# A change to a kernel

A Trainium2 kernel in raw Bass. Each change is traced through the code before it is run; then its result is given, and at the end why.

## The inputs

From the reference program:

~~~python
D_MODEL = 2048
BATCH = 1
SEQ = 512
DEPTH = 1
N_MIXERS = 4
HEAD_DIM = 128
N_HEADS = D_MODEL // HEAD_DIM
D_FF = 4 * D_MODEL
EPS = 1e-6
NEG = -1e30
BIG = 1e4
CONV_WIDTH = 3
NSA_KV_GROUPS = 4
NSA_HPG = N_HEADS // NSA_KV_GROUPS
CMP_LEN = 32
CMP_STRIDE = 16
SEL_LEN = 64
SEL_TOPK = 16
WINDOW = 512
Q_BLOCK = 128
SEL_Q_CHUNK = 64
POOL_WINDOWS = (2, 4, 8, 16)
POOL_GROUP = D_MODEL // len(POOL_WINDOWS)
NSA_IN_WIDTH = N_HEADS * HEAD_DIM + 6 * NSA_KV_GROUPS * HEAD_DIM + 3 * N_HEADS
kernel_name = 'hybrid_interleaved_conv_nsa_pool_stickbreak'
_drawn_inputs = setup_inputs
def setup_inputs(seed: int = 0) -> dict:
    key = jax.random.key(seed)
    ks = iter(jax.random.split(key, 32))
    f32 = jnp.float32
    D, dh, L = D_MODEL, HEAD_DIM, CMP_LEN
    nA, nB, nC, nD = (_n_layers_of(kd) for kd in range(N_MIXERS))
    def nrm(shape, fan_in, mult=1.0):
        return jax.random.normal(next(ks), shape, f32) * (mult * fan_in ** -0.5)
    def gain(shape):
        return 1.0 + 0.05 * jax.random.normal(next(ks), shape, f32)
    return {
        'x': jax.random.normal(next(ks), (BATCH, SEQ, D), f32),
        'mix_norm': gain((DEPTH, D)),
        'mlp_norm': gain((DEPTH, D)),
        'mlp_w1': nrm((DEPTH, D, D_FF), D),
        'mlp_w2': nrm((DEPTH, D_FF, D), D_FF),
        'conv_w_in': nrm((nA, D, 3 * D), D),
        'conv_w': nrm((nA, CONV_WIDTH, D), CONV_WIDTH),
        'conv_w_out': nrm((nA, D, D), D),
        'nsa_w_in': nrm((nB, D, NSA_IN_WIDTH), D),
        'nsa_q_gain': gain((nB, dh)),
        'nsa_k_gain': gain((nB, 3, dh)),
        'nsa_cmp_pos': 0.5 * jax.random.normal(next(ks), (nB, 2, L, dh), f32),
        'nsa_cmp_w1': nrm((nB, 2, L * dh, dh), L * dh),
        'nsa_cmp_w2': nrm((nB, 2, dh, dh), dh),
        'nsa_w_out': nrm((nB, N_HEADS * dh, D), N_HEADS * dh),
        'pool_w': nrm((nC, len(POOL_WINDOWS), POOL_GROUP, POOL_GROUP), POOL_GROUP),
        'pool_scale': gain((nC, D)),
        'sb_w_in': nrm((nD, D, 3 * N_HEADS * dh), D),
        'sb_q_gain': gain((nD, dh)),
        'sb_k_gain': gain((nD, dh)),
        'sb_w_out': nrm((nD, N_HEADS * dh, D), N_HEADS * dh),
    }
def setup_inputs(seed=0):
    import zlib
    import numpy as np
    out = dict(_drawn_inputs(seed))
    spreads = {}
    factors = {}
    for name, (base, spread) in spreads.items():
        noise = np.random.default_rng([zlib.crc32(name.encode()), seed]).standard_normal(out[name].shape)
        drawn = base * np.exp(spread * noise) if base else spread * noise
        out[name] = jnp.asarray(drawn.astype(out[name].dtype))
    for name, factor in factors.items():
        out[name] = (out[name] * factor).astype(out[name].dtype)
    return out
~~~

## The kernel

This version passes the check below. Parts that the changes do not touch are left out, as marked.

~~~python
from contextlib import ExitStack
import concourse.bass as bass
from concourse import mybir
P = 128
F32 = mybir.dt.float32
F32R = mybir.dt.float32r
U16 = mybir.dt.uint16
ALU = mybir.AluOpType
ACT = mybir.ActivationFunctionType
EPS = 1e-6
BW = 512
NT = BW // P
RING = 4
WARM = 18
HALF = 256
STAGES = 5
L11, S1, S2, L12, S3, S4, L22 = range(7)
NPROD = 7
PRODUCTS = range(NPROD)
R11, R12, R22, R21 = range(4)
T1, T2, T3, T4 = 1, 2, 3, 4
RAW_OF = (R11, R11, R11, R21, R12, R22, R21)
SLOTS = 2 * NPROD
PLAIN_TURNS, PLAIN_SLOTS = 2, 8
L21 = 7
PLAIN_RAWS = (R11, R12, R21, R22)
PLAIN_LEFTS = {R11: (L11, L21), R12: (L11, L21), R21: (L12, L22), R22: (L12, L22)}
PLAIN_BANK = {(0, 0): 0, (1, 0): 2, (0, 1): 3, (1, 1): 1}
def first_slot(v):
    return PLAIN_SLOTS * min(v, PLAIN_TURNS) + SLOTS * max(v - PLAIN_TURNS, 0)
def slot_of(j):
    return 2 * j
def pair_added(q):
    return 12 * (q - 1)
def pair_copied(q):
    return 5 * (q - 1)
ROTATE = (S1, S2, S3, S4, L22)
GATED, GATE, MIXED, UP = range(4)
KINDS = (GATED, GATED, GATE, GATED, GATED, GATE, MIXED, MIXED) + (UP,) * 8
GATED_BLOCK = {0: 0, 1: 2, 3: 1, 4: 3}
Z0, Z1, MIX0, UP0 = 2, 5, 6, 8
NQP = len(KINDS)
V_OUT, V_UP, V_DOWN = 2 * MIX0, 2 * UP0, 2 * NQP
TURNS = [0]
for _kind in KINDS:
    TURNS.append(TURNS[-1] + (2 if _kind == GATED else 4))
def by_transfer(q):
    return 2 if KINDS[q] == GATED else int(KINDS[q] == UP and q < NQP - 1)
TURNED, TRANSFERS = [0], [0]
# ... lines 50 to 52 left out
RECTIFIED = [8 * sum(k in (GATE, UP) for k in KINDS[:q]) for q in range(NQP + 1)]
FORMED_U = [4 * sum(k == GATED for k in KINDS[:q]) for q in range(NQP + 1)]
DIRECT_OF = {Z1: 2, MIX0 + 1: 3}
SET_PAIRS = [Z0, MIX0] + list(range(UP0, NQP))
SPILL_SET = {q: n for n, q in enumerate(SET_PAIRS)}
DIRECT_TURN = {0: 0, 1: 1, V_OUT + 1: 2, V_UP + 1: 3}
SPILLS = (L11, L22, L12, S1, S3, S2, S4)
FORMED = {3: 1, 4: 2, 5: 3, 6: 4}
SPLIT_AT = {(0, 4): 0, (0, 6): 1, (0, 8): 2, (0, 10): 3, (0, 12): 4, (1, 0): 5, (1, 3): 6}
FORM_AT = {(0, 9): (0, 1), (0, 12): (2,), (1, 1): (3,)}
LATE = {(0, 9): 0, (1, 5): 1, (1, 12): 2, (2, 12): 3, (3, 5): 4, (3, 12): 5, (4, 12): 6}
LATE_FORM = {(2, 5): (0, 1), (3, 9): (2,), (4, 5): (3,)}
DIRECT_SPLIT, DIRECT_FORM = {}, {}
for _d, _v in ((2, V_OUT), (3, V_UP)):
    DIRECT_SPLIT.update({(_v, 8): (_d, L11), (_v, 9): (_d, S1), (_v, 11): (_d, S2), (_v, 12): (_d, L12),
                         (_v, 13): (_d, S3), (_v + 1, 1): (_d, S4), (_v + 1, 3): (_d, L22)})
    DIRECT_FORM.update({(_v, 8): (_d, (0,)), (_v, 10): (_d, (1,)), (_v, 11): (_d, (2,)), (_v, 12): (_d, (3,))})
DIRECT_ORDER = [(0, L12), (0, L22), (0, S3), (1, L11), (1, L21), (0, S1), (0, S2), (0, S4), (1, L12), (1, L22), (1, S3),
                (1, S1), (1, S2), (1, S4)] + [(d, j) for d in (2, 3) for j in PRODUCTS]
def direct_done(d, j):
    return DIRECT_ORDER.index((d, j)) + 1
FORM_COUNT = {0: {S1: 1, S3: 2, S2: 3, S4: 4}, 1: {S1: 1, S3: 2, S2: 3, S4: 4},
              2: {S1: 1, S2: 2, S3: 3, S4: 4}, 3: {S1: 1, S2: 2, S3: 3, S4: 4}}
def shared(v):
    return (S2, L12, S3, S4, L22) if v < V_UP else (S2, S3, S4, L22)
def chunk(v):
    return v % 2 ^ v // 2 % 2
STAY = (L11, S1)
def spilled_of(c):
    return [n for n in PRODUCTS if c != 1 or SPILLS[n] not in STAY]
def loaded(v):
    if v == V_UP:
        return tuple(j for j in PRODUCTS if j not in STAY)
    if v >= V_DOWN or v == V_OUT:
        return PRODUCTS
    return () if v in DIRECT_TURN or chunk(v) == chunk(v - 1) else shared(v)
def loads(v, j):
    return sum(j in loaded(w) for w in range(v + 1))
def t3_by_transfer(v):
    return PLAIN_TURNS <= v < V_OUT + 2 or V_UP <= v < V_DOWN
KEPT = (5, 5, 0, 4)
NORM_X, NORM_M = 6, 14
def conv_mlp_layer(nc, xt, x, x_blocks, turns, cols_dram, out, FF):
    D, S = xt.shape
    CW = 3
    DT = D // P
    NQ = D // BW
    NC = FF // (2 * BW)
    NP = NQ // 2
    NV = V_DOWN + NC * NP
    NSETS = len(SET_PAIRS)
    assert S == BW and DT == 16 and NQ == 4 and NC == NQP - UP0 and turns.shape[0] == 4 * NV
    xt_v = xt.rearrange("(k p) t -> p k t", p=P)
    x_v = x.rearrange("(j p) f -> p j f", p=P)
    out_v = out.rearrange("(j p) f -> p j f", p=P)
    spill = nc.dram_tensor("spill", (NSETS, NPROD, 2, P, NT, HALF), F32).ap()
    act_kept = nc.dram_tensor("act_kept", (4, NPROD, 2, P, NT, HALF), F32).ap()
    mixed = nc.dram_tensor("mixed", (2, NQ, P, 2, BW), F32).ap()
    KB = 1024
    base = 17 * KB
    ACTS1, RAW, RING_AT, ACTS2 = base, base + 56 * KB, base + 88 * KB, base + 120 * KB
    SUMS = ACTS2 + 32 * KB + (CW - 1) * NT * 4
    QUADS, STAGE = SUMS + 16 * KB, SUMS + 32 * KB
    MISC = STAGE + 4 * STAGES * KB
    with ExitStack() as ctx:
        def at(name, where, shape, dt=F32):
            return nc.alloc_sbuf_tensor_at(name, shape, dt, offset=where)
        def sem(name):
            return ctx.enter_context(nc.semaphore(name))
        acts1 = [at(f"act{j}", ACTS1 + 8 * KB * j, [P, 2, NT, HALF], F32R) for j in PRODUCTS]
        acts2 = {j: at(f"act2_{j}", ACTS2 + 8 * KB * n, [P, 2, NT, HALF], F32R) for n, j in enumerate((L11, S1, L12, S3))}
        raw = at("raw", RAW, [P, 4, NT, BW])
        ring = [at(f"ring{i}", RING_AT + 8 * KB * i, [P, 2, 2, BW], F32R) for i in range(RING)]
        q_s1, q_s2, q_s3, q_s4 = (at(f"sum{n}", SUMS + 4 * KB * n, [P, 2, BW]) for n in range(4))
        quads1 = at("quads1", QUADS, [P, 2, NT, HALF])
        quads2 = at("quads2", QUADS + 8 * KB, [P, 2, NT, HALF])
        stage = [at(f"stage{i}", STAGE + 4 * KB * i, [P, NT, HALF], F32R) for i in range(STAGES)]
        q_first = [at("sum_first_mix", ACTS2 + 16 * KB, [P, 2, BW]), at("sum_first", QUADS + 8 * KB, [P, 2, BW])]
        q_l22 = [at("sum_l22_mix", ACTS2 + 20 * KB, [P, 2, BW]), at("sum_l22", QUADS + 4 * KB, [P, 2, BW])]
        u_pad = at("u_pad", ACTS2 + 24 * KB, [P, NT, CW - 1 + S])
        planes = [at(f"planes{i}", where, [P, 2, 2 * BW], U16) for i, where in enumerate((STAGE + 4 * KB, ACTS2 + 24 * KB))]
        planes_t = [at(f"planes_t{i}", where, [P, 4 * NT, P], U16) for i, where in enumerate((STAGE + 8 * KB, ACTS2 + 28 * KB))]
        x_tok = [at("x_tok0", QUADS, [P, D]), at("x_tok1", QUADS + 8 * KB, [P, D]),
                 at("x_tok2", ACTS2 + 16 * KB, [P, D]), at("x_tok3", ACTS2 + 24 * KB, [P, D])]
        later1 = at("later1", STAGE + 4 * KB, [P, 2, NT, HALF])
        later2 = at("later2", STAGE + 12 * KB, [P, 2, NT, HALF])
        direct_s = at("direct_s", STAGE, [P, NT, HALF])
        DOWN = {"x11": ACTS2, "x21": ACTS2 + 8 * KB, "x22": ACTS2 + 16 * KB, "x12": ACTS2 + 24 * KB}
        x11, x21, x22, x12 = (at(n, DOWN[n], [P, NP, 2, BW]) for n in ("x11", "x21", "x22", "x12"))
        sum_s1 = [at("sum_s1_0", SUMS + 4 * KB, [P, 2, BW]), at("sum_s1_1", SUMS + 8 * KB, [P, 2, BW])]
        sum_s2 = [at("sum_s2_0", SUMS, [P, 2, BW]), at("sum_s2_1", SUMS + 12 * KB, [P, 2, BW])]
        quad = {"L11": quads1[:, 0], "L21": quads1[:, 1], "L12": quads2[:, 0], "L22": quads2[:, 1]}
        later = {"L11": later1[:, 0], "L21": later1[:, 1], "L12": later2[:, 0], "L22": later2[:, 1]}
        eye = at("eye", MISC, [P, P])
        cols = at("cols", MISC + 512, [P, (2 + CW) * DT])
        ones = at("ones", MISC + 832, [P, P])
        junk = at("junk", MISC + 832, [P, BW], mybir.dt.bfloat16)
        NORM = MISC + 832 + KB
        part, part2 = at("part", NORM, [P, NT]), at("part2", NORM + 32, [P, 4, NT])
        var_t, root_t, rstd_x, rstd_sq, rstd_m = (at(n, NORM + 96 + 32 * i, [P, NT]) for i, n in enumerate(
            ("var_t", "root_t", "rstd_x", "rstd_sq", "rstd_m")))
        pairs = [ctx.enter_context(nc.psum_tensor(f"pair{i}", [P, 2, BW], F32)) for i in range(NT)]
# ... lines 155 to 171 left out
        root_ready = sem("root_ready")
        pad_ready = sem("pad_ready")
        u_formed = sem("u_formed")
        y_first = sem("y_first")
        y_step = sem("y_step")
        act_formed = sem("act_formed")
        act_hi_ready = sem("act_hi_ready")
        act_lo_ready = sem("act_lo_ready")
        act_out = sem("act_out")
        first_copied = sem("first_copied")
        copied = sem("copied")
        added = sem("added")
        x_added = {q: sem(f"x_added{q}") for q in ("11", "12", "21", "22")}
        rectified = sem("rectified")
        quad_turned = sem("quad_turned")
        quad_ready = sem("quad_ready")
        z_formed = sem("z_formed")
        planes_out = sem("planes_out")
        planes_in = sem("planes_in")
        merged = sem("merged")
        stage_hi = sem("stage_hi")
        stage_lo = sem("stage_lo")
        spilled = [sem(f"spilled{i}") for i in range(STAGES)]
        mixed_out = [sem(f"mixed_out{m}") for m in range(4)]
        mixed_in = {q: sem(f"mixed_in{q}") for q in ("11", "12", "21", "22")}
        raw_turn_in = [sem(f"raw_turn_in{i}") for i in range(4)]
        act_in = [sem(f"act_in{j}") for j in PRODUCTS]
        t_formed = sem("t_formed")
        t3_in = [sem("t3_in0"), sem("t3_in1")]
        hi_ready = sem("hi_ready")
        lo_ready = sem("lo_ready")
        used = sem("used")
        taken = sem("taken")
        seeded = sem("seeded")
        summed = sem("summed")
        stored = sem("stored")
        MIX, MLP, TAPS = 0, DT, 2 * DT
        FINISHED = (6, 9, 11, 12)
        def formed(v, t):
            before = sum(3 if t3_by_transfer(w) else 4 for w in range(PLAIN_TURNS, v))
            return 2 * (before + ({T1: 1, T2: 2, T4: 3}[t] if t3_by_transfer(v) else t))
        def t3_added(v):
            return 16 * sum(t3_by_transfer(w) for w in range(v + 1))
        def staged(n):
            return 2 * sum(len(spilled_of(c)) for c in range(n))
        def stage_uses(n, i):
            return (staged(n) + STAGES - 1 - i) // STAGES
        def stage_use(c, n):
            return staged(c) + 2 * spilled_of(c).index(n)
        def spills_done(eng, n):
            for i in range(STAGES):
                eng.wait_ge(spilled[i], 16 * stage_uses(n + 1, i))
        def product_done(eng, v, j):
            eng.wait_ge(used, first_slot(v) + slot_of(j) + 2)
        def act_place(v, j):
            if v >= V_DOWN or j in shared(v):
                return acts1[j]
            if j == L21:
                return (acts1, acts2)[chunk(v)][S1]
            second = chunk(v) if v < V_UP or j not in STAY else 1 - chunk(v)
            return acts2[j] if second else acts1[j]
        def direct_quads(d):
            return later if d == 1 else quad
        def direct_value(d, j):
            if j in (S1, S2):
                return direct_s[:]
            return direct_quads(d)[{L11: "L11", L21: "L21", L12: "L12", S3: "L21", S4: "L12", L22: "L22"}[j]]
        def quads_there(eng, d, names, turned):
            if d == 0:
                for n in names:
                    eng.wait_ge(x_scaled[n], NT)
            elif d == 1:
                eng.wait_ge(later_scaled, 2 * NT)
            else:
                eng.wait_ge(quad_ready, TURNS[(Z1, MIX0 + 1)[d - 2]] + turned)
        def quads_free(eng, q):
            if q == MIX0:
                eng.wait_ge(act_lo_ready, 3 * NPROD)
            elif q == UP0:
                eng.wait_ge(act_lo_ready, 4 * NPROD)
            elif q in (3, 4):
                eng.wait_ge(stage_lo, NPROD)
            elif q > MIX0:
                eng.wait_ge(stage_lo, NPROD * (SPILL_SET[q - 1] + 1))
        def raw_of(v, s):
            return PLAIN_RAWS[s // 2] if v < PLAIN_TURNS else RAW_OF[s // 2]
        def sums_of(q):
            late = q >= UP0
            return q_first[late], q_s1, q_s2, q_s3, q_s4, q_l22[late]
        def read_out(eng, n):
            v, i = n // 5, n % 5
            if v >= V_DOWN:
                eng.wait_ge(taken, n - 5 * V_DOWN + 1)
            elif v % 2:
                eng.wait_ge(added, pair_added(v // 2) + (2, 3, 8, 11, 12)[i])
            else:
                eng.wait_ge(copied, pair_copied(v // 2) + i + 1)
        HOLDS = {L11: "L11", S1: "L22", S2: "L22", L12: "L12", S3: "L21", S4: "L12", L22: "L22"}
        block = ctx.enter_context(nc.Block())
        @block.sync
        def _(sp):
            def load_raw(v, r):
                sp.dma_start(raw[:, r, :, :], turns[4 * v + r]).then_inc(raw_turn_in[r], 16)
            def load_x(place, k, half, on):
                sp.dma_start(place, xt_v[:, k:k + NT, HALF * half:HALF * (half + 1)]).then_inc(on, 16)
            def load_tokens(t):
                sp.dma_start(x_tok[t][:], x_v[:, t, :]).then_inc(x_tok_in[t], 16)
            def load_act(v, j):
                if v >= V_DOWN:
                    source = spill[2 + (v - V_DOWN) % NC, j]
                elif v < V_OUT:
                    source = act_kept[chunk(v), j]
                elif chunk(v):
                    source = act_kept[3, j]
                else:
                    source = spill[int(v >= V_UP), j]
                for half in range(2):
                    sp.dma_start(acts1[j][:, half].bitcast(F32), source[half]).then_inc(act_in[j], 16)
            def load_mixed(q, place):
                t, f = int(q[0]) - 1, int(q[1]) - 1
                for p in range(NP):
                    sp.dma_start(place[:, p], mixed[t, 2 * p + f]).then_inc(mixed_in[q], 16)
            def store(p, t, f, place):
                o = slice(BW * (2 * p + f), BW * (2 * p + f + 1))
                sp.dma_start(out_v[:, 2 * t:2 * t + 2, o], place).then_inc(stored, 16)
            def stores(p):
                u = NC * p + NC - 1
                sp.wait_ge(summed, 8 * p + 3)
                store(p, 0, 0, x11[:, p])
                sp.wait_ge(summed, 8 * p + 7)
                store(p, 1, 1, sum_s1[p][:])
                sp.wait_ge(taken, 5 * u + 4)
                store(p, 0, 1, x12[:, p])
                if p < NP - 1:
                    sp.wait_ge(taken, 5 * u + 5)
                    store(p, 1, 0, x21[:, p])
                    return
                for i in range(2):
                    sp.wait_ge(taken, 5 * u + 5 + i)
                    o = slice(BW * 2 * p, BW * (2 * p + 1))
                    sp.dma_start(out_v[:, 2 + i, o], x21[:, p, i]).then_inc(stored, 16)
            sp.dma_start(quad["L11"][:, 0:2], xt_v[:, 0:2, 0:HALF]).then_inc(first_x_in, 16)
            for k in range(2):
                sp.dma_start(raw[:, R11, k, :], turns[R11, :, k]).then_inc(first_raw_in[k], 16)
            load_x(quad["L21"], 0, 1, x_in["L21"])
            sp.dma_start(raw[:, R11, 2:4, :], turns[R11, :, 2:4]).then_inc(raw_turn_in[R11], 16)
            sp.dma_start(quad["L11"][:, 2:4], xt_v[:, 2:4, 0:HALF]).then_inc(x_in["L11"], 16)
            load_raw(0, R12)
            load_x(quad["L12"], DT // 2, 0, x_in["L12"])
            load_x(quad["L22"], DT // 2, 1, x_in["L22"])
            load_raw(0, R21)
            load_raw(0, R22)
            for half in range(2):
                load_x(later1[:, half], NT, half, later_in[0])
            for half in range(2):
                load_x(later2[:, half], DT // 2 + NT, half, later_in[1])
            for t in (2, 3):
                load_tokens(t)
            for v in range(PLAIN_TURNS):
                for n, r in enumerate(PLAIN_RAWS):
                    sp.wait_ge(lo_ready, first_slot(v) + 2 * n + 2)
                    load_raw(v + 1, r)
                    if v == 1 and r == R11:
                        sp.wait_ge(act_lo_ready, direct_done(0, S4))
                        for t in (0, 1):
                            load_tokens(t)
            for v in range(PLAIN_TURNS, NV - 1):
                if v % 2 == 0 and v <= V_DOWN and by_transfer(v // 2 - 1):
                    q = v // 2 - 1
                    for n in range(TRANSFERS[q], TRANSFERS[q + 1]):
                        sp.wait_ge(planes_out, 2 * n + 2)
                        sp.dma_start_transpose(planes_t[KINDS[q] == UP][:], planes[KINDS[q] == UP][:].rearrange(
                            "p z e -> p (z e)")).then_inc(planes_in, 16)
                after = v + 1
                if after in (V_OUT, V_UP) or after >= V_DOWN:
                    spills_done(sp, 2 + (after - V_DOWN) % NC if after >= V_DOWN else int(after == V_UP))
                if after == V_DOWN:
                    for m in range(4):
                        sp.wait_ge(mixed_out[m], 16 * NP)
                for j, r in enumerate((None, R11, R12, R22, R21, None, None)):
                    if after in (3, V_UP + 3) and j == loaded(after)[0]:
                        sp.wait_ge(act_out, 16 * 2 * sum(KEPT[:{3: 2, V_UP + 3: 4}[after]]))
                    if j in loaded(after):
                        product_done(sp, v, j)
                        load_act(after, j)
                    if r == R11:
                        sp.wait_ge(t_formed, formed(v, T4))
                        load_raw(after, r)
                    elif r is not None:
                        sp.wait_ge(lo_ready, first_slot(v) + {R12: 10, R22: 12, R21: 14}[r])
                        load_raw(after, r)
                    if after == V_DOWN and j in (L11, S1, L12, S3):
                        product_done(sp, v, j)
                        if j == S3:
                            sp.wait_ge(quad_ready, TURNS[NQP - 1])
                        if j != L11:
                            q, place = {S1: ("21", x21), L12: ("22", x22), S3: ("12", x12)}[j]
# ... lines 369 to 373 left out
            stores(NP - 1)
            sp.wait_ge(stored, 16 * (4 * NP + 1))
        @block.gpsimd
        def _(pool):
# ... lines 378 to 381 left out
            def keep_act(d, *which):
                for j in which:
                    pool.wait_ge(act_lo_ready, direct_done(d, j))
                    for half in range(2):
                        pool.dma_start(act_kept[d, j, half], acts1[j][:, half].bitcast(F32)).then_inc(act_out, 16)
            def put_spill(c, n):
                if n not in spilled_of(c):
                    return
                for half in range(2):
                    w = stage_use(c, n) + half
                    pool.wait_ge((stage_hi, stage_lo)[half], NPROD * c + n + 1)
                    pool.dma_start(spill[c, SPILLS[n], half], stage[w % STAGES][:].bitcast(F32)).then_inc(
                        spilled[w % STAGES], 16)
            def put_spills(v):
                for (odd, _), n in SPLIT_AT.items():
                    if odd == v % 2 and v // 2 - 1 in SPILL_SET:
                        put_spill(SPILL_SET[v // 2 - 1], n)
            def add_t3(v):
                pool.wait_ge(t_formed, formed(v, T1))
                for half in range(2):
                    k = slice(2 * half, 2 * half + 2)
                    pool.dma_start(raw[:, R12, k], turns[4 * v + R22, :, k], accum_op=ALU.add).then_inc(t3_in[half], 16)
            def add_x(q, name, place):
                t, f = int(name[0]) - 1, int(name[1]) - 1
                pool.dma_start(place[:], x_blocks[t, q - MIX0 + 2 * f], accum_op=ALU.add).then_inc(x_added[name], 16)
            def put_mixed(q, m):
                first, s1, _, _, s4, l22 = sums_of(q)
                place, t, f = ((first, 0, 0), (s1, 1, 1), (s4, 0, 1), (l22, 1, 0))[m]
                pool.wait_ge(added, pair_added(q) + FINISHED[m])
                pool.dma_start(mixed[t, q - MIX0 + 2 * f], place[:]).then_inc(mixed_out[m], 16)
# ... lines 412 to 444 left out
        def _(act):
            def split_lead_hi(name, k):
                act.wait_ge(first_x_in if name == "L11" and k < 2 else x_in[name], 16)
                place = act_place(0, {"L11": L11, "L21": L21}[name])
                nc.scalar.activation(place[:, 0, k, :], quad[name][:, k, :], ACT.Copy,
                                     scale=cols[:, MIX + k:MIX + k + 1]).then_inc(lead_hi[name], 1)
            def split_first_hi(k):
                act.wait_ge(first_raw_in[k], 16)
                nc.scalar.activation(ring[0][:, 0, k, :], raw[:, R11, k, :], ACT.Copy).then_inc((first_hi, hi_ready)[k], 1)
            def copy_plain(n):
                act.wait_ge(used, 2 * PLAIN_SLOTS - (2 if n < 2 else 0))
                if n < 2:
                    act.wait_ge(squared, 1)
                o = sums_of(0)[(0, 5, 4, 1)[n]]
                nc.scalar.activation(o[:], pairs[(0, 2, 3, 1)[n]][:], ACT.Copy).then_inc(plain_copied, 1)
            def scale_later(n):
                act.wait_ge(later_in[n], 32)
                for i in range(NT):
                    k = MIX + NT + n * DT // 2 + i
                    o = (later1, later2)[n][:, :, i, :]
                    nc.scalar.activation(o, o, ACT.Copy, scale=cols[:, k:k + 1]).then_inc(later_scaled, 1)
            def square_tokens(t):
                act.wait_ge(x_tok_in[t], 16)
                nc.scalar.activation(x_tok[t][:], x_tok[t][:], ACT.Square, accum_out=part[:, t:t + 1]).then_inc(squared, 1)
            def root_of(step):
                act.wait_ge(norm_step, step)
                nc.scalar.activation(root_t[:], var_t[:], ACT.Sqrt).then_inc(root_ready, 1)
            def direct_hi(d, j):
# ... lines 473 to 484 left out
                elif d > 1:
                    product_done(act, v - 2 if d == 3 and j in STAY else v - 3, j)
                    if d == 3 and j in (L12, S3):
                        act.wait_ge(quad_turned, TURNED[UP0])
                        for m in (0, 3):
                            act.wait_ge(mixed_out[m], 16 * NP)
                nc.scalar.activation(act_place(v, j)[:, 0], direct_value(d, j), ACT.Copy).then_inc(act_hi_ready, 1)
            def split_turn_hi(v, s):
                g = first_slot(v) + s
# ... lines 494 to 506 left out
                nc.scalar.activation(ring[g % RING][:, 0], raw[:, raw_of(v, s), 2 * (s % 2):2 * (s % 2) + 2, :],
                                     ACT.Copy).then_inc(hi_ready, 1)
            def place_read(q, m):
                if KINDS[q] == GATED:
                    act.wait_ge(u_formed, FORMED_U[q] + (2, 4, 2, 4)[m])
                else:
                    act.wait_ge(quad_turned, TURNED[q] + m + 1)
                if KINDS[q] == MIXED:
                    act.wait_ge(mixed_out[m], 16 * (q - MIX0 + 1))
            def copy_product(q, i):
                v = 2 * q
                product_done(act, v, ROTATE[i])
                if i == 4 and q == UP0:
                    act.wait_ge(act_lo_ready, direct_done(3, S3))
                elif i == 4 and q > UP0:
                    act.wait_ge(stage_lo, NPROD * SPILL_SET[q - 1] + SPILLS.index(S3) + 1)
                elif q > 0 and i in (0, 3, 4):
                    place_read(q - 1, {0: 1, 3: 2, 4: 3}[i])
                elif q > 1:
                    act.wait_ge(added, pair_added(q - 1) + {1: 7, 2: 10}[i])
                nc.scalar.activation(sums_of(q)[1 + i][:], pairs[2 + (5 * v + i) % 2][:], ACT.Copy).then_inc(copied, 1)
            def copy_first(q):
                product_done(act, 2 * q + 1, L11)
                if q == UP0:
                    act.wait_ge(act_lo_ready, direct_done(3, S4))
                elif q > UP0:
                    act.wait_ge(stage_lo, NPROD * (SPILL_SET[q - 1] + 1))
                elif q > 0:
                    place_read(q - 1, 0)
                nc.scalar.activation(sums_of(q)[0][:], pairs[0][:], ACT.Copy).then_inc(first_copied, 1)
            def scale_tokens(q, m):
                first, s1, _, _, s4, l22 = sums_of(q)
                o, t = ((first, 0), (s1, 1), (s4, 0), (l22, 1))[m]
                act.wait_ge(added, pair_added(q) + FINISHED[m])
                act.wait_ge(norm_step, NORM_X if KINDS[q] == GATE else NORM_M)
                rstd = rstd_x if KINDS[q] == GATE else rstd_m
                for i in range(2):
                    nc.scalar.activation(o[:, i, :], o[:, i, :], ACT.Copy if KINDS[q] == GATE else ACT.Relu,
                                         scale=rstd[:, 2 * t + i:2 * t + i + 1]).then_inc(rectified, 1)
            def square_quad(q, m):
                act.wait_ge(quad_turned, TURNED[q] + m + 1)
                quads_free(act, q)
                nc.scalar.activation(quad[("L11", "L22", "L12", "L21")[m]].rearrange("p a t -> p (a t)"),
                                     pairs[1][:].rearrange("p a t -> p (a t)"), ACT.Square).then_inc(quad_ready, 1)
            def put_planes(q, m):
                if KINDS[q] == GATED:
                    act.wait_ge(u_formed, FORMED_U[q] + 2 * (m + 1))
                    act.wait_ge(act_formed, 8)
                    act.wait_ge(act_lo_ready, direct_done(1, S3))
                    if q > Z0:
                        for i in (1, 2):
                            act.wait_ge(spilled[i], 16 * stage_uses(1, i))
                else:
                    act.wait_ge(rectified, RECTIFIED[q] + 2 * m + 2)
                first, _, _, _, _, l22 = sums_of(q)
                held = first if KINDS[q] == GATED and m == 0 else l22
                words = held[:].bitcast(U16).rearrange("p t (b c z) -> p z b t c", c=P, z=2)
                for z in range(2):
                    nc.scalar.activation(planes[KINDS[q] == UP][:, z].rearrange("p (b t c) -> p b t c", b=NT, t=2),
                                         words[:, z], ACT.Copy).then_inc(planes_out, 1)
            def turned_words(q, z):
                return planes_t[KINDS[q] == UP][:, 2 * NT * z:2 * NT * (z + 1)]
            def square_planes(q):
                act.wait_ge(planes_in, 16 * (TRANSFERS[q] + 1))
                quads_free(act, q)
                o = quad["L21"]
                words = o.bitcast(U16).rearrange("p a (t z) -> p z (a t)", z=2)
                for z in range(2):
                    nc.scalar.activation(words[:, z], turned_words(q, z).rearrange("p a t -> p (a t)"),
                                         ACT.Copy).then_inc(merged, 1)
                act.wait_ge(merged, 2 * (q - UP0 + 1))
                o = o.rearrange("p a t -> p (a t)")
                nc.scalar.activation(o, o, ACT.Square).then_inc(quad_ready, 1)
            def by_channels():
                return pairs[1][:].rearrange("p a (b t) -> p (a b) t", b=2)
            def take_u(q, half):
                act.wait_ge(planes_in, 16 * (TRANSFERS[q] + half + 1))
                act.wait_ge(y_step, 2 * FORMED_U[q])
                act.wait_ge(pad_ready, 1)
                first = 2 * (CW - 1 + HALF * half)
                words = u_pad[:].bitcast(U16)[:, :, first:first + 2 * HALF].rearrange("p a (t z) -> p z a t", z=2)
                for z in range(2):
                    ins = nc.scalar.activation(words[:, z], turned_words(q, z).rearrange("p (a b) t -> p a (b t)", b=2), ACT.Copy)
                ins.then_inc(quad_ready, 1)
            def first_tap(q, i):
                tile = NT * GATED_BLOCK[q] + i
                act.wait_ge(quad_ready, TURNS[q + 1])
                quads_free(act, q)
                o = (quads1, quads2)[GATED_BLOCK[q] // 2][:, :, i, :]
                nc.scalar.activation(o, u_pad[:, i, 0:S].rearrange("p (a t) -> p a t", a=2), ACT.Copy,
                                     scale=cols[:, TAPS + tile:TAPS + tile + 1]).then_inc(y_first, 1)
            def take_mixed(q, m):
                act.wait_ge(quad_turned, TURNED[q] + m + 1)
                quads_free(act, q)
                f = (0, 1, 1, 0)[m]
                for i in range(NT):
                    tile = MLP + NT * (q - MIX0 + 2 * f) + i
                    ins = nc.scalar.activation(quad[("L11", "L22", "L12", "L21")[m]][:, i, :], by_channels()[:, i, :],
                                               ACT.Copy, scale=cols[:, tile:tile + 1])
                ins.then_inc(quad_ready, 1)
            def square_mixed(q, m, n):
                first, s1, _, _, s4, l22 = sums_of(q)
                o, t, f = ((first, 0, 0), (s1, 1, 1), (s4, 0, 1), (l22, 1, 0))[m]
                act.wait_ge(added, pair_added(q) + FINISHED[m])
                for i in range(2):
                    act.wait_ge(squared, NT + 8 * (q - MIX0) + 2 * n + i)
                    nc.scalar.activation(junk[:], o[:, i, :], ACT.Square,
                                         accum_out=part2[:, 2 * (q - MIX0) + f, 2 * t + i:2 * t + i + 1]).then_inc(squared, 1)
            def split_z_hi(c, n):
# ... lines 616 to 618 left out
                if n not in spilled_of(c):
                    j = SPILLS[n]
                    product_done(act, V_UP - 2, j)
                    nc.scalar.activation(act_place(V_UP, j)[:, 0], quad[HOLDS[j]], ACT.Copy).then_inc(stage_hi, 1)
                    return
                w = stage_use(c, n)
                if w >= STAGES:
                    act.wait_ge(spilled[w % STAGES], 16 * (w // STAGES))
                nc.scalar.activation(stage[w % STAGES][:], quad[HOLDS[SPILLS[n]]], ACT.Copy).then_inc(stage_hi, 1)
            act.dma_start(cols[:], cols_dram).then_inc(cols_in, 16)
            act.wait_ge(ones_ready, 1)
            nc.scalar.activation(root_t[:], ones[:, 0:NT], ACT.Copy).then_inc(table_in, 1)
            act.wait_ge(table_in, 1)
            act.wait_ge(cols_in, 16)
# ... lines 633 to 662 left out
            split_turn_hi(1, 1)
            direct_hi(0, S4)
            split_turn_hi(1, 2)
            split_turn_hi(1, 3)
# ... lines 667 to 676 left out
            for v in range(PLAIN_TURNS, NV):
                q = v // 2
                for s in range(SLOTS):
                    split_turn_hi(v, s)
                    if v == PLAIN_TURNS:
# ... lines 682 to 687 left out
                        if s == 2:
                            direct_hi(1, S4)
                        if s == 3:
                            copy_plain(2)
# ... lines 692 to 699 left out
                    if v < V_DOWN and v % 2 == 1:
                        if s in (1, 3):
                            copy_product(q, {1: 3, 3: 4}[s])
                        if s == 5:
                            copy_first(q)
                        if s == 13 and KINDS[q] in (GATE, UP):
                            scale_tokens(q, 0)
                    if 2 <= v <= V_DOWN and v % 2 == 0:
                        kind = KINDS[q - 1]
                        if kind in (GATE, UP) and s in (2, 3, 4):
                            scale_tokens(q - 1, s - 1)
                        if kind == UP and s in (3, 5, 6):
                            square_quad(q - 1, {3: 0, 5: 1, 6: 2}[s])
                        if kind == UP and by_transfer(q - 1) and s == 5:
                            put_planes(q - 1, 3)
                        if kind == UP and s == 7 and not by_transfer(q - 1):
                            square_quad(q - 1, 3)
                        if kind == UP and by_transfer(q - 1) and s == 8:
                            square_planes(q - 1)
                        if kind == GATED and s in (6, 8):
                            take_u(q - 1, s // 2 - 3)
                        if kind == GATED and s in (4, 6):
                            put_planes(q - 1, s // 2 - 2)
                        if kind == GATED and s in (9, 10, 11, 12):
                            first_tap(q - 1, s - 9)
                        if kind == MIXED and s in (3, 5, 6, 7):
                            take_mixed(q - 1, {3: 0, 5: 1, 6: 2, 7: 3}[s])
                        if kind == MIXED and s in (4, 8, 10, 11):
                            square_mixed(q - 1, *{4: (1, 0), 8: (2, 1), 10: (0, 2), 11: (3, 3)}[s])
                    if v < V_DOWN and (v % 2, s) in SPLIT_AT and q - 1 in SPILL_SET:
                        split_z_hi(SPILL_SET[q - 1], SPLIT_AT[v % 2, s])
                    if v >= V_DOWN and (v - V_DOWN, s) in LATE:
                        split_z_hi(NSETS - 1, LATE[v - V_DOWN, s])
        @block.vector
        def _(dve):
            def link(ins, on, value):
                ins.then_inc(on, 1)
                dve.wait_ge(on, value)
            def form(o, a, b, op, on):
                nc.vector.tensor_tensor(o, a, b, op).then_inc(on, 1)
            def split_lead_lo(name, k):
                dve.wait_ge(lead_hi[name], k + 1)
                place = act_place(0, {"L11": L11, "L21": L21}[name])
                nc.vector.scalar_tensor_tensor(out=place[:, 1, k, :], in0=quad[name][:, k, :],
                                               scalar=cols[:, MIX + k:MIX + k + 1], in1=place[:, 0, k, :].bitcast(F32),
                                               op0=ALU.mult, op1=ALU.subtract).then_inc(lead_lo[name], 1)
            def split_first_lo(k):
                dve.wait_ge((first_hi, hi_ready)[k], 1)
                nc.vector.tensor_tensor(ring[0][:, 1, k, :], raw[:, R11, k, :], ring[0][:, 0, k, :].bitcast(F32),
                                        ALU.subtract).then_inc((first_lo, lo_ready)[k], 1)
            def scale_x(name):
                if name in lead_lo:
                    dve.wait_ge(lead_lo[name], NT)
                else:
                    dve.wait_ge(x_in[name], 16)
                for i in range(NT):
                    o = quad[name][:, i, :]
                    k = MIX + (0 if name in lead_lo else DT // 2) + i
                    nc.vector.tensor_scalar(o, o, cols[:, k:k + 1], None, ALU.mult).then_inc(x_scaled[name], 1)
            def direct_form(d, f):
                held = direct_quads(d)
                s = direct_s[:]
                if f == 0:
                    quads_there(dve, d, ("L21", "L22"), 4)
                    if d == 0:
                        dve.wait_ge(act_lo_ready, direct_done(0, L22))
                    if d == 1:
                        dve.wait_ge(act_formed, 4)
                        dve.wait_ge(act_lo_ready, direct_done(0, S2))
                    elif d > 1:
                        dve.wait_ge(spilled[0], 16 * stage_uses(d - 1, 0))
                    form(s, held["L21"], held["L22"], ALU.subtract, act_formed)
                elif f == 1:
                    dve.wait_ge(act_lo_ready, direct_done(d, S1))
                    dve.wait_ge(act_formed, 4 * d + 1)
                    form(s, s, held["L11"], ALU.subtract, act_formed)
                elif f == 2:
# ... lines 777 to 779 left out
                    if d == 1:
                        dve.wait_ge(act_lo_ready, direct_done(1, L21))
                    form(held["L21"], held["L11"], held["L21"], ALU.subtract, act_formed)
                else:
                    dve.wait_ge(act_lo_ready, direct_done(d, L12))
                    dve.wait_ge(act_formed, 4 * d + FORM_COUNT[d][S2])
                    form(held["L12"], held["L12"], s, ALU.add, act_formed)
            def direct_lo(d, j):
                dve.wait_ge(act_hi_ready, direct_done(d, j))
                o = act_place((0, 1, V_OUT + 1, V_UP + 1)[d], j)
                nc.vector.tensor_tensor(o[:, 1], direct_value(d, j), o[:, 0].bitcast(F32),
                                        ALU.subtract).then_inc(act_lo_ready, 1)
            def form_z(c, f):
                o, a, b, op, split = (("L22", "L21", "L22", ALU.subtract, 2), ("L21", "L11", "L21", ALU.subtract, 1),
                                      ("L22", "L22", "L11", ALU.subtract, 4),
                                      ("L12", "L12", "L22", ALU.add, 3))[f]
                dve.wait_ge(quad_ready, TURNS[SET_PAIRS[c] + 1])
                dve.wait_ge(stage_lo, NPROD * c + split)
                if f >= 2:
                    dve.wait_ge(z_formed, 4 * c + f)
                form(quad[o], quad[a], quad[b], op, z_formed)
# ... lines 801 to 813 left out
            def form_weights(v, t):
                o, a, b = ((R11, R12, R11), (R11, R22, R11), (R12, R22, R12), (R21, R21, R11))[t - 1]
                if t == T1:
                    dve.wait_ge(raw_turn_in[R12], 16 * (v + 1))
                elif t == T2:
                    dve.wait_ge(raw_turn_in[R22], 16 * (v + 1))
                dve.wait_ge(lo_ready, first_slot(v) + slot_of({T1: L11, T2: S1, T3: S1, T4: L12}[t]) + 2)
                if t in (T2, T4):
                    dve.wait_ge(t_formed, formed(v, {T2: T1, T4: T2}[t]))
                for k in (0, 2):
                    nc.vector.tensor_tensor(raw[:, o, k:k + 2], raw[:, a, k:k + 2], raw[:, b, k:k + 2],
                                            ALU.add).then_inc(t_formed, 1)
            def split_turn_lo(v, s):
                g = first_slot(v) + s
                dve.wait_ge(hi_ready, g + 1)
                nc.vector.tensor_tensor(ring[g % RING][:, 1], raw[:, raw_of(v, s), 2 * (s % 2):2 * (s % 2) + 2, :],
                                        ring[g % RING][:, 0].bitcast(F32), ALU.subtract).then_inc(lo_ready, 1)
            def add_pair(q, n):
# ... lines 832 to 854 left out
                else:
                    nc.vector.tensor_tensor(o, other, o, ALU.add).then_inc(added, 1)
            def form_u(q, half):
                first, s1, _, _, s4, l22 = sums_of(q)
                o, other = ((first, s4), (l22, s1))[half]
                if q == 0:
                    dve.wait_ge(plain_copied, (3, 4)[half])
                else:
                    dve.wait_ge(added, pair_added(q) + (11, 12)[half])
                dve.wait_ge(norm_step, NORM_X)
                for i in range(2):
# ... lines 866 to 868 left out
            def more_taps(q, i):
                tile = NT * GATED_BLOCK[q] + i
                done = 2 * (FORMED_U[q] + i)
                o = (quads1, quads2)[GATED_BLOCK[q] // 2][:, :, i, :]
                dve.wait_ge(y_first, FORMED_U[q] + i + 1)
                for j in (1, 2):
                    k = TAPS + DT * j + tile
                    link(nc.vector.scalar_tensor_tensor(out=o, in0=u_pad[:, i, j:j + S].rearrange("p (a t) -> p a t", a=2),
                                                        scalar=cols[:, k:k + 1], in1=o, op0=ALU.mult, op1=ALU.add),
                         y_step, done + j)
            def gate(q, m):
                dve.wait_ge(quad_turned, TURNED[q] + m + 1)
                dve.wait_ge(y_step, 2 * FORMED_U[q])
                o = quad[("L11", "L22", "L12", "L21")[m]].rearrange("p a t -> p (a t)")
                nc.vector.tensor_tensor(o, pairs[1][:].rearrange("p a t -> p (a t)"), o, ALU.mult).then_inc(quad_ready, 1)
            def variance(value, step):
                link(nc.vector.tensor_scalar(var_t[:], value, 1.0 / D, EPS, ALU.mult, ALU.add), norm_step, step)
            def norm_of_tokens(r, roots, step):
                dve.wait_ge(root_ready, roots)
                link(nc.vector.reciprocal(r, root_t[:]), norm_step, step)
                link(nc.vector.scalar_tensor_tensor(out=root_t[:], in0=r, scalar=-0.5, in1=r, op0=ALU.mult,
                                                    op1=ALU.mult), norm_step, step + 1)
                link(nc.vector.tensor_tensor(root_t[:], root_t[:], var_t[:], ALU.mult), norm_step, step + 2)
                link(nc.vector.scalar_tensor_tensor(out=r, in0=root_t[:], scalar=1.5, in1=r, op0=ALU.add,
                                                    op1=ALU.mult), norm_step, step + 3)
            def place_of(u, j):
                p = u // NC
                return {S1: sum_s1, S2: sum_s2}[j][p][:] if j in (S1, S2) else {L12: x11, S3: x22, S4: x12, L22: x21}[j][:, p]
            def add_product(u, j):
# ... lines 898 to 912 left out
                if u % NC == NC - 1 and j in (S4, L22):
                    dve.wait_ge(summed, 8 * (u // NC) + {S4: 5, L22: 8}[j])
                nc.vector.tensor_tensor(o, bank, o, ALU.subtract if u % NC == 0 and j == S3 else ALU.add).then_inc(taken, 1)
            def add_last():
                u = NC * NP - 1
                n = 5 * u + ROTATE.index(L22)
                o, bank = place_of(u, L22), pairs[2 + (5 * V_DOWN + n) % 2][:]
                dve.wait_ge(taken, n - 4)
                dve.wait_ge(summed, 8 * (u // NC) + 8)
                for t in range(2):
                    dve.wait_ge(used, first_slot(NV - 1) + slot_of(L22) + 1 + t)
                    nc.vector.tensor_tensor(o[:, t], bank[:, t], o[:, t], ALU.add).then_inc(taken, 1)
# ... lines 925 to 1096 left out
        def _(pe):
# ... lines 1098 to 1113 left out
            def plain_tile(v, r, left, k, t):
                w = ring[(PLAIN_SLOTS * v + 2 * PLAIN_RAWS.index(r) + k // 2) % RING]
                bank = pairs[PLAIN_BANK[int(left in (L21, L22)), int(r in (R12, R22))]][:, t, :]
                opens, closes = v == 0 and r in (R11, R12), v == PLAIN_TURNS - 1 and r in (R21, R22)
                a = act_place(v, left)
                whi, wlo = w[:, 0, k % 2, :], w[:, 1, k % 2, :]
                hi, lo = (a[:, half, k, P * t:P * (t + 1)] for half in range(2))
                for n, (stationary, moving) in enumerate(((hi, wlo), (lo, whi), (hi, whi))):
                    mm = nc.tensor.matmul(bank, stationary, moving, start=(opens and k == 0 and n == 0),
                                          stop=(closes and k == NT - 1 and n == 2))
                return mm
# ... lines 1125 to 1139 left out
            def act_ready(v, j):
                if v == PLAIN_TURNS:
                    pe.wait_ge(act_lo_ready, direct_done(1, j))
                elif v in DIRECT_TURN:
                    pe.wait_ge(act_lo_ready, direct_done(DIRECT_TURN[v], j))
                elif v == V_UP and j in STAY:
                    pe.wait_ge(stage_lo, NPROD + SPILLS.index(j) + 1)
                elif j in loaded(v):
                    pe.wait_ge(act_in[j], 32 * loads(v, j))
# ... lines 1149 to 1174 left out
            for v in range(PLAIN_TURNS):
                for s in range(PLAIN_SLOTS):
# ... lines 1177 to 1179 left out
                    for left in PLAIN_LEFTS[r]:
                        if v > 0 or left in (L12, L22):
                            pe.wait_ge(act_lo_ready, direct_done(v, left))
                        for k in (2 * (s % 2), 2 * (s % 2) + 1):
                            if v == 0 and s < 2:
# ... lines 1185 to 1212 left out
def kernel(x, mix_norm, mlp_norm, mlp_w1, mlp_w2, conv_w_in, conv_w, conv_w_out, **unused):
# ... lines 1214 to 1216 left out
    _, S, D = x.shape
    FF = mlp_w1.shape[2]
    NQ = D // BW
    def quads(w):
        if w.shape[1] == 2:
            w = w.copy()
            w[1::2] = w[1::2, ::-1].copy()
        return _np.stack([w[:, :, 0, 0], w[:, :, 0, 1], w[:, :, 1, 1], w[:, :, 1, 0]], axis=2).reshape(-1, P, NT, BW)
    def turns_of(w, order):
        w = _np.asarray(w)[0]
        w = w.reshape(2, 2, NT, P, -1, BW)[:, :, :, :, order].reshape(2, 2, NT, P, -1, 2, BW)
        return quads(w.transpose(4, 1, 0, 5, 3, 2, 6))
# ... lines 1229 to 1240 left out
    args = [nc.dram_tensor(f"in_{n}", a.shape, F32, kind="ExternalInput").ap() for n, a in arrays.items()]
    out = nc.dram_tensor("out", (S, D), F32, kind="ExternalOutput").ap()
# ... lines 1243 to 1246 left out
~~~

## The check

Each version is built for the chip and then run in the instruction-level simulator with its race detector on. The run must end, and the outputs must be finite and agree with the reference within bounds. A version can fail by a data race, a semaphore race, a deadlock, NaN or inf, wrong values, a read of memory that it has not written, or a refusal by the build. The simulator fills memory that was never written with NaN and refuses most reads of bytes that still belong to an earlier tile.

## Change 1, to the kernel above

~~~diff
--- before.py
+++ after.py
@@ -130,8 +130,10 @@
         q_first = [at("sum_first_mix", ACTS2 + 16 * KB, [P, 2, BW]), at("sum_first", QUADS + 8 * KB, [P, 2, BW])]
         q_l22 = [at("sum_l22_mix", ACTS2 + 20 * KB, [P, 2, BW]), at("sum_l22", QUADS + 4 * KB, [P, 2, BW])]
         u_pad = at("u_pad", ACTS2 + 24 * KB, [P, NT, CW - 1 + S])
-        planes = [at(f"planes{i}", where, [P, 2, 2 * BW], U16) for i, where in enumerate((STAGE + 4 * KB, ACTS2 + 24 * KB))]
-        planes_t = [at(f"planes_t{i}", where, [P, 4 * NT, P], U16) for i, where in enumerate((STAGE + 8 * KB, ACTS2 + 28 * KB))]
+        PLANES_AT = (STAGE + 4 * KB, STAGE + 12 * KB, ACTS2 + 24 * KB)
+        TURNED_AT = (STAGE + 8 * KB, STAGE + 16 * KB, ACTS2 + 28 * KB)
+        planes = [at(f"planes{i}", where, [P, 2, 2 * BW], U16) for i, where in enumerate(PLANES_AT)]
+        planes_t = [at(f"planes_t{i}", where, [P, 4 * NT, P], U16) for i, where in enumerate(TURNED_AT)]
         x_tok = [at("x_tok0", QUADS, [P, D]), at("x_tok1", QUADS + 8 * KB, [P, D]),
                  at("x_tok2", ACTS2 + 16 * KB, [P, D]), at("x_tok3", ACTS2 + 24 * KB, [P, D])]
         later1 = at("later1", STAGE + 4 * KB, [P, 2, NT, HALF])
@@ -255,6 +257,8 @@
                 eng.wait_ge(stage_lo, NPROD * (SPILL_SET[q - 1] + 1))
         def raw_of(v, s):
             return PLAIN_RAWS[s // 2] if v < PLAIN_TURNS else RAW_OF[s // 2]
+        def plane_set(q, m):
+            return m if KINDS[q] == GATED else 2
         def sums_of(q):
             late = q >= UP0
             return q_first[late], q_s1, q_s2, q_s3, q_s4, q_l22[late]
@@ -340,8 +344,8 @@
                     q = v // 2 - 1
                     for n in range(TRANSFERS[q], TRANSFERS[q + 1]):
                         sp.wait_ge(planes_out, 2 * n + 2)
-                        sp.dma_start_transpose(planes_t[KINDS[q] == UP][:], planes[KINDS[q] == UP][:].rearrange(
-                            "p z e -> p (z e)")).then_inc(planes_in, 16)
+                        i = plane_set(q, n - TRANSFERS[q])
+                        sp.dma_start_transpose(planes_t[i][:], planes[i][:].rearrange("p z e -> p (z e)")).then_inc(planes_in, 16)
                 after = v + 1
                 if after in (V_OUT, V_UP) or after >= V_DOWN:
                     spills_done(sp, 2 + (after - V_DOWN) % NC if after >= V_DOWN else int(after == V_UP))
@@ -552,9 +556,9 @@
                 if KINDS[q] == GATED:
                     act.wait_ge(u_formed, FORMED_U[q] + 2 * (m + 1))
                     act.wait_ge(act_formed, 8)
-                    act.wait_ge(act_lo_ready, direct_done(1, S3))
+                    act.wait_ge(act_lo_ready, direct_done(1, S4))
                     if q > Z0:
-                        for i in (1, 2):
+                        for i in (1, 2, 3, 4):
                             act.wait_ge(spilled[i], 16 * stage_uses(1, i))
                 else:
                     act.wait_ge(rectified, RECTIFIED[q] + 2 * m + 2)
@@ -562,17 +566,17 @@
                 held = first if KINDS[q] == GATED and m == 0 else l22
                 words = held[:].bitcast(U16).rearrange("p t (b c z) -> p z b t c", c=P, z=2)
                 for z in range(2):
-                    nc.scalar.activation(planes[KINDS[q] == UP][:, z].rearrange("p (b t c) -> p b t c", b=NT, t=2),
+                    nc.scalar.activation(planes[plane_set(q, m)][:, z].rearrange("p (b t c) -> p b t c", b=NT, t=2),
                                          words[:, z], ACT.Copy).then_inc(planes_out, 1)
-            def turned_words(q, z):
-                return planes_t[KINDS[q] == UP][:, 2 * NT * z:2 * NT * (z + 1)]
+            def turned_words(q, m, z):
+                return planes_t[plane_set(q, m)][:, 2 * NT * z:2 * NT * (z + 1)]
             def square_planes(q):
                 act.wait_ge(planes_in, 16 * (TRANSFERS[q] + 1))
                 quads_free(act, q)
                 o = quad["L21"]
                 words = o.bitcast(U16).rearrange("p a (t z) -> p z (a t)", z=2)
                 for z in range(2):
-                    nc.scalar.activation(words[:, z], turned_words(q, z).rearrange("p a t -> p (a t)"),
+                    nc.scalar.activation(words[:, z], turned_words(q, 3, z).rearrange("p a t -> p (a t)"),
                                          ACT.Copy).then_inc(merged, 1)
                 act.wait_ge(merged, 2 * (q - UP0 + 1))
                 o = o.rearrange("p a t -> p (a t)")
@@ -586,7 +590,7 @@
                 first = 2 * (CW - 1 + HALF * half)
                 words = u_pad[:].bitcast(U16)[:, :, first:first + 2 * HALF].rearrange("p a (t z) -> p z a t", z=2)
                 for z in range(2):
-                    ins = nc.scalar.activation(words[:, z], turned_words(q, z).rearrange("p (a b) t -> p a (b t)", b=2), ACT.Copy)
+                    ins = nc.scalar.activation(words[:, z], turned_words(q, half, z).rearrange("p (a b) t -> p a (b t)", b=2), ACT.Copy)
                 ins.then_inc(quad_ready, 1)
             def first_tap(q, i):
                 tile = NT * GATED_BLOCK[q] + i
@@ -718,8 +722,8 @@
                             square_planes(q - 1)
                         if kind == GATED and s in (6, 8):
                             take_u(q - 1, s // 2 - 3)
-                        if kind == GATED and s in (4, 6):
-                            put_planes(q - 1, s // 2 - 2)
+                        if kind == GATED and s in (3, 4):
+                            put_planes(q - 1, s - 3)
                         if kind == GATED and s in (9, 10, 11, 12):
                             first_tap(q - 1, s - 9)
                         if kind == MIXED and s in (3, 5, 6, 7):
~~~

### Trace

1. Hunks, in order.
 - Allocation: `planes` and `planes_t` go from two buffers each to three. Set 0 keeps STAGE+4/+8 KB, a new set 1 takes STAGE+12/+16 KB, and the UP set moves to index 2 at its old addresses ACTS2+24/+28 KB.
 - `plane_set(q, m)`: m for GATED, else 2.
 - SP: the transpose picks its buffers with `plane_set(q, n - TRANSFERS[q])`. `planes_in` remains the one semaphore.
 - `put_planes`: waits for `direct_done(1, S4)` instead of S3, and for `spilled[1..4]` instead of `spilled[1..2]`. The write goes to the chosen set.
 - `turned_words` gets an `m`; `square_planes` passes 3, `take_u` passes `half`.
 - ACT schedule: GATED `put_planes` moves from s = 4, 6 to s = 3, 4. `take_u` stays at s = 6, 8.

2. Addresses. A plane buffer is 2·1024·2 = 4096 bytes per partition, and a turned buffer is 16·128·2 = 4096 bytes. Set 1 therefore covers STAGE+12..+20 KB. `MISC = STAGE + 4 * STAGES * KB` is STAGE+20 KB, so the top byte ends where `eye` begins. Set 1 coincides with `stage[3]`, `stage[4]` and `later2`.

3. Indices. For q = 0, `TRANSFERS[0]` is 0 and n runs 0, 1, giving sets 0, 1. For a transferring UP pair, n − TRANSFERS[q] is 0 and `plane_set` gives 2; `put_planes(q, 3)` and `square_planes` also give 2. Writer, transpose and reader use the same set, and the UP buffers are at the old bytes.

4. Does set 1 overwrite `later2` while d = 1 still reads it? `DIRECT_ORDER` places (1, S4) last of d = 1, at count 14, and S4 reads later L12, which lies in `later2`. The new wait `direct_done(1, S4)` is 14, counted by `direct_lo` on VectorE. `act_formed >= 8` covers the forms of d = 0 and d = 1. At v = 2, `direct_hi(1, S4)` is issued at s = 2, before the s = 3 call. The changed wait closes this.

5. Does set 1 collide with spill stages? Set 0 of the spills (pair 2) has 14 uses: stage 3 takes w = 3, 8, 13 and stage 4 takes w = 4, 9. `stage_uses(1, 3)` = (14+1)//5 = 3 and `stage_uses(1, 4)` = 14//5 = 2, so both waits count all of them. They come from turns 6 and 7; the first gated pair past Z0 is q = 3, whose planes are put at v = 8. The next spill set starts with pair 6 at v = 14, after `take_u(4, 1)` at v = 10 has waited for its transposes and read. Stages 3 and 4 are covered by the added indices.

6. Can ACT at s = 3 wait on something behind it? At v = 2, `copy_plain(2)` runs in s = 3 before `put_planes(0, 0)`, and `form_u(0, 0)` needs `plain_copied` 3. `put_planes(0, 1)` at s = 4 needs `u_formed` 4, hence `copy_plain(3)`. The call of `copy_plain(3)` and the position of `form_u` in VectorE's loop are in left-out lines. For later pairs, GATE pairs already make ACT wait at s = 3 and s = 4 for `added` 11 and 12, the same sums `form_u` waits for; the place of `form_u` itself is unprinted. A cycle is not shown by printed lines, so this remains an open risk only.

7. The transposes and their completion count. The old ACT order within turn 2q+2 was put m = 0 at s = 4, then at s = 6 first `take_u(q, 0)` and after it put m = 1. SP issues transfer n after `planes_out >= 2 * n + 2`. Transfer 1 needed `planes_out` 4, which came only after ACT had passed `planes_in >= 16`. At most one transpose was outstanding on `planes_in`.

8. New order, q = 0. At s = 3 `put_planes(0, 0)` raises `planes_out` to 2, and SP issues transfer 0 (set 0, `planes_in` +16). At s = 4 `put_planes(0, 1)` raises it to 4. Its waits are `u_formed`, `act_formed` and `act_lo_ready`; none names `planes_in`. SP then passes `planes_out >= 4` and issues transfer 1 (set 1, again `planes_in` +16). Between the two SP instructions the only wait is on `planes_out`. Nothing requires transfer 0 to be complete.

9. What does `take_u(0, 0)` at s = 6 prove? It waits `planes_in >= 16 * (0 + 0 + 1)` = 16. With both transfers outstanding, the count can reach 16 from a mixture of increments of transfers 0 and 1. Does issue from one SP queue settle it? The Trainium skill's page "DMA: Bandwidth & Descriptors" states that the increments come from engines that finish independently, that completion is not FIFO per issuing engine, and that two DMAs in flight on one semaphore can let such a wait pass before the first has landed; it calls for one semaphore per in-flight slot. So the wait does not identify transfer 0, and `turned_words(0, 0, z)` may read `planes_t[0]` early. This suspicion does not close.

10. Remaining trips.
 - `take_u(0, 1)` waits 32, the full total of both transfers, so it is exact.
 - q = 1: `put_planes(1, 0)` follows `take_u(0, 1)`, so the count is exactly 32 when it starts. Transfers 2 and 3 are then outstanding together, and `take_u(1, 0)` waits 48 with two sources again.
 - q = 3 and q = 4 repeat with 16·5 and 16·7.
 - UP pairs have one transfer each, after earlier totals are consumed, and are unaffected.

11. Are concurrent transposes themselves a fault here? Both are issued from SP, which is one descriptor stream; the corruption warning on that same page concerns two different streams. No other transpose is printed, so only the shared count matters.

12. Weighing. Addresses, spill waits and index mapping hold. The ambiguous `planes_in` wait follows from printed lines for all four gated pairs and is met first at v = 2, s = 6. An ACT/VectorE ordering cycle at s = 3 or 4 is possible only through unseen lines and ranks below it. An early read of `planes_t[0]` is a consequence of the same wait. The forecast is that the check reports a semaphore race on `planes_in`.

Verdict before the run: it fails with a semaphore race (chance of passing: 10 in 100).

### Result

The version failed with a semaphore race.

~~~text
SemaphoreRace: Activation (I-1828) waits for semaphore $151 planes_in >= 16, which can be met by SP (I-153) (incremented it to 16) and also by SP (I-155) (incremented it to 32): on hardware the wait may pass after either.
~~~

## Trying a fix

Steps 8 and 9 found this fault: the Activation wait `planes_in >= 16` is `take_u(0, 0)`, and SP's I-153 and I-155 are transfers 0 and 1, whose increments bring 16 and 32. Each plane set needs its own completion semaphore, keeping both transposes outstanding.

~~~diff
--- before.py
+++ after.py
@@ -190,5 +190,5 @@
         z_formed = sem("z_formed")
         planes_out = sem("planes_out")
-        planes_in = sem("planes_in")
+        planes_in = [sem(f"planes_in{i}") for i in range(len(PLANES_AT))]
         merged = sem("merged")
         stage_hi = sem("stage_hi")
@@ -346,5 +346,5 @@
                         sp.wait_ge(planes_out, 2 * n + 2)
                         i = plane_set(q, n - TRANSFERS[q])
-                        sp.dma_start_transpose(planes_t[i][:], planes[i][:].rearrange("p z e -> p (z e)")).then_inc(planes_in, 16)
+                        sp.dma_start_transpose(planes_t[i][:], planes[i][:].rearrange("p z e -> p (z e)")).then_inc(planes_in[i], 16)
                 after = v + 1
                 if after in (V_OUT, V_UP) or after >= V_DOWN:
@@ -572,5 +572,5 @@
                 return planes_t[plane_set(q, m)][:, 2 * NT * z:2 * NT * (z + 1)]
             def square_planes(q):
-                act.wait_ge(planes_in, 16 * (TRANSFERS[q] + 1))
+                act.wait_ge(planes_in[plane_set(q, 3)], 16 * (q - UP0 + 1))
                 quads_free(act, q)
                 o = quad["L21"]
@@ -585,5 +585,5 @@
                 return pairs[1][:].rearrange("p a (b t) -> p (a b) t", b=2)
             def take_u(q, half):
-                act.wait_ge(planes_in, 16 * (TRANSFERS[q] + half + 1))
+                act.wait_ge(planes_in[plane_set(q, half)], 16 * (FORMED_U[q] // 4 + 1))
                 act.wait_ge(y_step, 2 * FORMED_U[q])
                 act.wait_ge(pad_ready, 1)
~~~

Each gated pair adds 16 to sets 0 and 1, so `take_u` waits 16, 32, 48, 64; UP pairs count from `UP0`. The next transfer into a set follows the preceding read through ACT's order and `planes_out`, so no wait has two sources. Two semaphores are added. The remaining risks are a left-out use of `planes_in` and a later gated pair stalling at s = 3 or 4; both look small beside the printed evidence. Chance of passing: 88 in 100.

The patched version passed the check.

The pass confirms that completion semaphores per plane set remove the race and that the s = 3 and 4 placement runs to the end; the patched version was not run on a chip. The patch cures the fault, with both transposes still outstanding and no order added beyond each read's own transfer. The set 2 semaphore was not tested alone. No other printed wait on `planes_in` needs mending.

## Why change 1 failed

The deciding rule is on the Trainium skill's page "DMA: Bandwidth & Descriptors": when two DMAs in flight share a semaphore, a wait for part of their total does not show which has landed. On a chip, `planes_t[0]` could then be read early (not run). Before the change, `take_u(q, 0)` came ahead of the second `put_planes` within s = 6, so the second transfer was issued only after the first had been waited for.

The trace in hindsight. Steps 8 and 9 decided it.

Step 10 has one false statement, "UP pairs have one transfer each": `by_transfer` gives 0 for q = 15, so only q = 8 to 14 transfer, seven of eight. The verdict is unaffected.

Step 6 left open an ordering cycle that depended on left-out lines. The patched version keeps the s = 3 and 4 placement and passed, so no such deadlock was met; the same pass supports the address and spill waits of steps 4 and 5, in the simulator.

To carry over. When a change gives transfers separate buffers so that two can be in flight, check whether they still increment one semaphore and whether a wait for a partial total lies between their issue and first read; the old order of consumer before next producer may have been what made that total exact.
